# A change to a kernel

A Trainium2 kernel in Tile. Each change is traced through the code before it is run; then its result is given, and at the end why.

## The inputs

From the reference program:

~~~python
D_MODEL = 1024
BATCH = 1
SEQ = 256
DEPTH = 4
GRID_W = 64
CTX_LEN = 256
N_MIXERS = 3
N_GDN_LAYERS = (DEPTH + 2) // 3
N_LRU_LAYERS = (DEPTH + 1) // 3
N_HG_LAYERS = DEPTH // 3
EPS = 1e-6
CONV_W = 4
CONV_PAD = (2, 1)
FFN_HIDDEN = -(-(8 * D_MODEL) // (3 * 256)) * 256
GDN_HEADS = 8
GDN_DK = 128
GDN_DV = 128
GDN_CHUNK = 64
GDN_QKV = GDN_HEADS * (2 * GDN_DK + GDN_DV)
GDN_Z = GDN_HEADS * GDN_DV
GDN_IN = GDN_QKV + GDN_Z + 4 * GDN_HEADS
LRU_WIDTH = D_MODEL
LRU_BLOCKS = 8
LRU_BW = LRU_WIDTH // LRU_BLOCKS
LRU_C = 8.0
HG_HEADS = 8
HG_DK = 128
HG_DV = D_MODEL // HG_HEADS
HG_CHUNK = 64
HG_QK = HG_HEADS * HG_DK
HG_V = HG_HEADS * HG_DV
HG_IN = 3 * HG_QK + 2 * HG_V
kernel_name = 'hybrid_gdn_rglru_hgrn2_flow_block'
~~~

The reference program's inputs, by name, type and shape:

~~~text
x: float32 [1, 256, 1024]
c: float32 [1, 1024]
ctx: float32 [1, 256, 1024]
c_ctx: float32 [1024]
ada_w: float32 [4, 1024, 6144]
ada_b: float32 [4, 6144]
norm_mix: float32 [4, 1024]
norm_ffn: float32 [4, 1024]
norm_final: float32 [1024]
ffn_w1: float32 [4, 1024, 2816]
ffn_w3: float32 [4, 1024, 2816]
ffn_w2: float32 [4, 2816, 1024]
gdn_w_in: float32 [2, 1024, 4128]
gdn_conv: float32 [2, 4, 3072]
gdn_a_log: float32 [2, 2, 8]
gdn_dt_bias: float32 [2, 2, 8]
gdn_norm: float32 [2, 128]
gdn_w_out: float32 [2, 1024, 1024]
lru_w_in: float32 [1, 1024, 2048]
lru_conv_w: float32 [1, 4, 1024]
lru_conv_b: float32 [1, 1024]
lru_w_r: float32 [1, 2, 8, 128, 128]
lru_b_r: float32 [1, 2, 1024]
lru_w_i: float32 [1, 2, 8, 128, 128]
lru_b_i: float32 [1, 2, 1024]
lru_lambda: float32 [1, 2, 1024]
lru_w_out: float32 [1, 1024, 1024]
hg_w_in: float32 [1, 1024, 5120]
hg_lb_logits: float32 [4, 1024]
hg_norm: float32 [1, 128]
hg_w_out: float32 [1, 1024, 1024]
~~~

## The kernel

This version passes the check below. Parts that the changes do not touch are left out, as marked.

~~~python
import numpy as np
import concourse.bass as bass
from concourse import mybir
from concourse.masks import make_identity
F32 = mybir.dt.float32
F32R = mybir.dt.float32r
BF16 = mybir.dt.bfloat16
U32 = mybir.dt.uint32
AF = mybir.ActivationFunctionType
ALU = mybir.AluOpType
PSUM = bass.MemoryType.PSUM
DRAM = bass.MemoryType.DRAM
P = 128
KT = 8
T = 512
TC = 256
DEPTH = 4
NH = 8
HB = 22
EPS = 1e-6
GRID_W = 64
ROWS = 4
GROUPS = ((0, 8), (8, 8), (16, 6))
LRU_GROUPS = ((0, 1), (2, 3), (4, 5), (6, 7))
PRM = {}
# ... lines 26 to 38 left out
NP_ = _layout()
class Net:
    def __init__(self, tc, I, out, layers=(0, 1, 2, 3), dump=None):
        self.tc, self.nc, self.I, self.out = tc, tc.nc, I, out
        self.layers, self.dump = layers, dump
        self.serial, self.ph = 0, "c"
    def nm(self, s):
        self.serial += 1
        return f"{self.ph}_{s}_{self.serial}"
    AHEAD, AHEAD_RAW = 2, 4
# ... lines 49 to 71 left out
    def load(self, src, w, pool=None):
        t = (pool or self.p_raw).tile([P, 1024], F32, tag="raw", name=self.nm("raw"))
        self.nc.sync.dma_start(t[:, :w], src)
        return t
    def load2(self, src):
        t = (self.p_ada or self.p_raw).tile([P, 2, T], F32, tag="raw", name=self.nm("raw"))
        self.nc.sync.dma_start(t, src)
        return t
    def take(self, *key, ahead=None):
        assert self.wplan[self.wpos][0] == key[0] and self.wplan[self.wpos][1] == key[1:], (key, self.wplan[self.wpos])
        self.wpos += 1
        self.fetch(self.AHEAD if ahead is None else ahead)
        return self.wready.pop(0)
    def fetch(self, ahead=AHEAD):
        nc = self.nc
        n = len(self.wplan)
        while self.wsplit_at < min(n, self.wpos + ahead):
            while self.wload_at < min(n, self.wsplit_at + 1):
                self.wload()
            t, w = self.wraw.pop(0)
            hi = self.p_w.tile([P, 1024], F32R, tag="whi", name=self.nm("whi"))
            lo = self.p_w.tile([P, 1024], F32R, tag="wlo", name=self.nm("wlo"))
            if self.hi_dve:
                nc.vector.tensor_copy(hi[:, :w], t[:, :w])
            else:
                nc.scalar.activation(hi[:, :w], t[:, :w], AF.Copy)
            nc.vector.tensor_tensor(out=lo[:, :w], in0=t[:, :w], in1=hi[:, :w].bitcast(F32), op=ALU.subtract)
            self.wready.append((hi, lo))
            self.wsplit_at += 1
        while self.wload_at < min(n, self.wpos + self.AHEAD_RAW):
            self.wload()
    def wload(self):
        name, idx, w = self.wplan[self.wload_at]
        if name == "w2":
            i, m, k0 = idx
            src = self.I[name][i, m, :, k0 * P : k0 * P + w]
        else:
            src = self.I[name]
            for x in idx:
                src = src[x]
        self.wraw.append((self.load(src, w), w))
        self.wload_at += 1
    def prm(self, name, a=0, b=None):
        at, w = PRM[name]
        return self.prm_t[:, at + a : at + (w if b is None else b)]
    def split(self, hi, lo, src):
        nc = self.nc
        nc.scalar.activation(hi, src, AF.Copy)
        nc.vector.tensor_tensor(out=lo, in0=src, in1=hi.bitcast(F32), op=ALU.subtract)
    def ps(self, tag):
        pool = {"d": self.p_d, "m": self.p_m, "o": self.p_o}[tag]
        return pool.tile([P, T], F32, tag=tag, name=self.nm("ps" + tag))
    def bank(self):
        self.nbank += 1
        return self.ps("ddmmmm"[self.nbank % 6])
# ... lines 127 to 139 left out
    def dense2(self, k1, k2, hs, ps1, ps2):
        w1, w2 = self.take(*k1), self.take(*k2, ahead=1)
        for s in range(2):
            for w, ps in ((w1, ps1), (w2, ps2)):
                self.dense(w, hs, s * TC, (s + 1) * TC, ps)
        return ps1, ps2
    def gather(self, po):
        first = []
        def add(out, lhsT, rhs, stop):
            ins = self.nc.tensor.matmul(out, lhsT, rhs, start=not first, stop=stop, skip_group_check=True)
            if first:
                self.behind(ins, first[0])
            else:
                first.append(ins)
            return ins
        return add
    def tr(self, out, in_):
        k = in_.shape[0]
        self.nc.tensor.transpose(out, in_, self.ident[:k, :k])
    def sigmoid(self, out, in_):
        nc = self.nc
        nc.scalar.activation(out, in_, AF.Exp, scale=-1.0)
        nc.scalar.activation(out, out, AF.Ln, bias=1.0)
        nc.scalar.activation(out, out, AF.Exp, scale=-1.0)
    def consts(self, pool):
        nc = self.nc
        self.prm_t = pool.tile([P, NP_], F32, name="prm")
        nc.sync.dma_start(self.prm_t, self.I["prm"])
        self.sc = pool.tile([P, KT, 32], F32, name="silu_c")
        nc.vector.memset(self.sc, 0.0)
        self.log_exp()
        sg = pool.tile([P, 16], F32, name="sig_c")
# ... lines 172 to 175 left out
        self.pick = pool.tile([P, 2, 32], F32, name="pick")
# ... lines 177 to 179 left out
        self.ident = pool.tile([P, P], F32, name="ident")
        make_identity(nc, self.ident)
        self.ones = pool.tile([P, P], F32, name="ones")
        nc.vector.memset(self.ones, 1.0)
        self.eps = pool.tile([P, 1], F32, name="eps")
        nc.vector.memset(self.eps, EPS)
        self.qeps = pool.tile([P, 1], F32, name="qeps")
        nc.vector.memset(self.qeps, P * EPS * EPS)
        self.tri = []
        for d in range(2):
            self.tri.append(pool.tile([P, P], F32, name=f"tri{d}"))
            self.causal(self.tri[d], self.ones, d, P)
    def causal(self, out, in_, d, n, chunks=1, fill=0.0):
        s = 1 if d == 0 else -1
        pattern = [[s, n]] if chunks == 1 else [[0, chunks], [s, n]]
        self.nc.gpsimd.affine_select(out=out, in_=in_, pattern=pattern, compare_op=ALU.is_ge, fill=fill, base=0, channel_multiplier=-s)
    def ada(self, i, summed):
        nc = self.nc
        mod = self.p_mod.tile([P, 48, 2], F32, tag="mod", name=f"mod{i}")
        self.mod[i] = mod
        for g in range(3):
            ps = self.ps("o")
            load = lambda kt, a: self.load(self.I["ada"][i, kt * P : (kt + 1) * P, g * 2048 + a * 1024 : g * 2048 + (a + 1) * 1024], 1024, self.p_ada)
            if summed:
                acc = [[self.p_ada.tile([P, 1024], F32, tag=f"acc{a}{s}", bufs=1, name=self.nm("acc")) for s in range(2)] for a in range(2)]
                for a in range(2):
                    for kt in range(KT):
                        w = load(kt, a)
                        for s in range(2):
                            o, c = acc[a][s], self.sc[:, kt, s : s + 1]
                            if kt == 0:
                                ins = nc.vector.tensor_scalar_mul(o, w, c)
# ... lines 212 to 216 left out
                for s in range(2):
                    for j in range(4):
                        nc.tensor.matmul(ps[32 * j : 32 * j + 32, :], self.pick[:, s, :], acc[j // 2][s][:, (j % 2) * T : (j % 2 + 1) * T],
                                         start=(s == 0), stop=(s == 1), tile_position=(0, 32 * j), skip_group_check=True)
                self.ada_out(i, g, ps, range(4))
# ... lines 222 to 233 left out
    def ada_out(self, i, g, ps, js):
        nc = self.nc
        sb = self.p_mod.tile([P, T], F32, tag="adasb", bufs=2, name=self.nm("adasb"))
        tp = self.ps("o")
        if len(js) == 4:
            nc.scalar.copy(sb, ps)
        else:
            nc.gpsimd.memset(sb, 0.0)
            for j in js:
                nc.scalar.copy(sb[32 * j : 32 * j + 32, :], ps[32 * j : 32 * j + 32, :])
        for q in range(4):
            self.tr(tp[:, q * P : (q + 1) * P], sb[:, q * P : (q + 1) * P])
        step = js[1] - js[0]
        pick = slice(js[0], js[-1] + 1, step)
        nc.vector.tensor_tensor(
            out=self.mod[i][:, g * 16 : (g + 1) * 16, :].rearrange("p (j q) s -> p q j s", q=4)[:, :, pick],
            in0=tp.rearrange("p (q j r) -> p q j r", q=4, j=4)[:, :, pick, 0:2],
            in1=self.prm(f"ada{i}", g * 16, (g + 1) * 16).rearrange("p (j q) -> p q j", q=4)[:, :, pick].unsqueeze(3).to_broadcast([P, 4, len(js), 2]),
            op=ALU.add)
    def step_ada(self, n=1):
        for _ in range(min(n, self.ada_left)):
            next(self.ada_gen)
            self.ada_left -= 1
    def start_ada(self, i, summed):
        self.ada_gen, self.ada_left = self.ada(i, summed), 51 if summed else 54
    def stats_begin(self, pool, ahead_x=3):
        self.ahead_x = ahead_x
        self.np_ = pool
        self.acc = [pool.tile([P, TC], F32, name=self.nm("acc")) for _ in range(2)]
        self.sq = [None, None]
    def stats_add(self, n, s):
        nc = self.nc
        x = self.x[n][:, s * TC : (s + 1) * TC]
        if n == 0:
            nc.scalar.activation(self.acc[s], x, AF.Square)
            return
        sq = self.np_.tile([P, TC], F32, tag="sq", bufs=4, name=self.nm("sq"))
        nc.scalar.activation(sq, x, AF.Square)
        if n < KT - 1:
            nc.vector.tensor_tensor(out=self.acc[s], in0=self.acc[s], in1=sq, op=ALU.add)
        else:
            self.sq[s] = sq
    def rstd(self, s):
        nc = self.nc
        ps = self.ps("m")
        nc.tensor.matmul(ps[:, :TC], self.ones, self.acc[s], start=True, stop=False)
        nc.tensor.matmul(ps[:, :TC], self.ones, self.sq[s], start=False, stop=True)
        r = self.np_.tile([P, TC], F32, tag=f"r{s}", bufs=1, name=self.nm("r"))
        nc.scalar.activation(r, ps[:, :TC], AF.Ln, bias=self.eps, scale=1.0 / 1024)
        nc.scalar.activation(r, r, AF.Exp, scale=-0.5)
        return r
    def behind(self, ins, first):
        self.tc.add_manual_dep(ins.ins, first.ins.name, mybir.DependencyInfo(mybir.DependencyClass.NoSync, mybir.DependencyReason.DATA), reason="order")
    def log_exp(self, last=None):
        ins = self.nc.scalar.preload_act_table_set("natural_log_exp_and_others")
        self.tc.keep_in_program_order(ins)
        if last is not None:
            self.behind(ins, last)
    def norm_mod(self, i, which, s, perm, ks=range(KT), r=None):
# ... lines 293 to 296 left out
        A = pool.tile([P, KT], F32, name=self.nm("A"))
        a, b = ks[0], ks[-1] + 1
        nc.vector.scalar_tensor_tensor(out=A[:, a:b], in0=mod[:, m0 + 8 + a : m0 + 8 + b, s], scalar=1.0, in1=self.prm(f"{which}{i}", a, b), op0=ALU.add, op1=ALU.mult)
        if r is None:
            r = self.rstd(s)
        tok = slice(s * TC, (s + 1) * TC)
        p = s == 1 and perm
        view = (lambda t: t.rearrange("p (r c) -> p r c", r=ROWS)) if p else (lambda t: t)
        dst = (lambda t: t.rearrange("p (c r) -> p r c", r=ROWS)) if p else (lambda t: t)
        for k in ks:
            hi, lo = self.h[k]
            bias, scale = mod[:, m0 + k, s : s + 1], A[:, k : k + 1]
            xr = pool.tile([P, TC], F32, tag="xr", bufs=self.ahead_x, name=self.nm("xr"))
            (nc.gpsimd if k % 2 else nc.vector).tensor_tensor(out=xr, in0=self.x[k][:, tok], in1=r, op=ALU.mult)
            hf = pool.tile([P, TC], F32, tag="hf", bufs=3, name=self.nm("hf"))
            if k % 3 == 1:
                nc.vector.tensor_scalar(out=hf, in0=xr, scalar1=scale, scalar2=bias, op0=ALU.mult, op1=ALU.add)
            else:
                nc.scalar.activation(hf, xr, AF.Identity, bias=bias, scale=scale)
            nc.scalar.activation(dst(hi[:, tok]), view(hf), AF.Copy)
            nc.vector.tensor_tensor(out=dst(lo[:, tok]), in0=view(hf), in1=dst(hi[:, tok].bitcast(F32)), op=ALU.subtract)
    def resid(self, ps, i, m, n, ss, perm=False, stats=False):
        nc = self.nc
        for s in ss:
            a, b = s * TC, (s + 1) * TC
            o, src = self.x[n][:, a:b], ps[:, a:b]
            if s == 1 and perm:
                o = o.rearrange("p (r c) -> p r c", r=ROWS)
                src = src.rearrange("p (c r) -> p r c", r=ROWS)
            self.mark = nc.vector.scalar_tensor_tensor(out=o, in0=src, scalar=self.mod[i][:, m * 8 + n, s : s + 1], in1=o, op0=ALU.mult, op1=ALU.add)
            if stats:
                self.stats_add(n, s)
# ... lines 329 to 344 left out
    def out_proj(self, wname, j, i, hs, ctx, perm):
        self.ph = f"L{i}op"
        self.nbank = 4
        with self.tc.tile_pool(name=self.nm("norm"), bufs=1) as pool:
            self.stats_begin(pool)
            self.last_blocks(lambda n: (wname, j, n), hs, ctx,
                             lambda ps, n, ss: self.resid(ps, i, 2, n, ss, perm, True),
                             lambda s: self.norm_mod(i, "nffn", s, False))
    def ffn(self, i, ctx, after):
# ... lines 354 to 356 left out
        with self.tc.tile_pool(name=self.nm("ada"), bufs=2) as self.p_ada, self.tc.tile_pool(name=self.nm("ffn"), bufs=1) as pool:
# ... lines 358 to 360 left out
            def some_ada(slabs):
                due[0] += slabs * steps
                while due[0] >= 1:
                    due[0] -= 1
                    self.step_ada()
            def up(g):
                k0, n = GROUPS[g]
                for hb in range(k0, k0 + n):
# ... lines 369 to 374 left out
                    s = pool.tile([P, T], F32, tag="s1", bufs=2, name=self.nm("s1"))
                    self.silu_ins = nc.scalar.activation(s[:, t0:T], p1[:, t0:T], AF.Silu)
                    gf = pool.tile([P, T], F32, tag="gf", bufs=2, name=self.nm("gf"))
                    self.mark = nc.vector.tensor_tensor(out=gf[:, t0:T], in0=s[:, t0:T], in1=p3[:, t0:T], op=ALU.mult)
                    hi = pool.tile([P, T], F32R, tag="ghi", bufs=14, name=self.nm("ghi"))
                    lo = pool.tile([P, T], F32R, tag="glo", bufs=14, name=self.nm("glo"))
# ... lines 381 to 384 left out
            def down(g):
                k0, n = GROUPS[g]
                hs = [gs[k0 + b] for b in range(n)]
                ss = (0, 1) if ctx else (1,)
                if g == 2:
                    self.ph = f"L{i}d"
                    self.last_blocks(lambda m: ("w2", i, m, k0), hs, ctx, lambda ps, m, ss: self.resid(ps, i, 5, m, ss, False, True), after)
                    return
                for m in range(KT):
                    ps = self.dense(self.take("w2", i, m, k0), hs, t0, T, self.bank())
                    self.resid(ps, i, 5, m, ss)
                    some_ada(1)
            up(0)
            down(0)
            up(1)
            down(1)
            up(2)
            self.step_ada(100)
            self.p_ada = None
            self.log_exp(self.silu_ins)
            with self.tc.tile_pool(name=self.nm("norm"), bufs=1) as npool:
                self.stats_begin(npool)
                down(2)
    def conv(self, ps, acc, taps, bias=None, s0=0):
        nc = self.nc
        t0 = s0 * TC
        nc.scalar.activation(acc[:, t0:], ps[:, t0:], AF.Identity, scale=taps[2], bias=0.0 if bias is None else bias)
        a = acc.rearrange("p (s l) -> p s l", l=TC)[:, s0:]
        x = ps.rearrange("p (s l) -> p s l", l=TC)[:, s0:]
        for j in (1, 0, 3):
            d = j - 2
            lo, hi = max(0, -d), TC - max(0, d)
            nc.vector.scalar_tensor_tensor(out=a[:, :, lo:hi], in0=x[:, :, lo + d : hi + d], scalar=taps[j], in1=a[:, :, lo:hi], op0=ALU.mult, op1=ALU.add)
    def gdn(self, i, j, ctx, perm):
        nc, tc = self.nc, self.tc
        t0 = 0 if ctx else TC
        c0 = 0 if ctx else 2
        s0 = 0 if ctx else 1
        def proj(nb, a=0):
            ps = self.dense(self.take("w_gin", j, nb, ahead=0), self.h, a, T)
            due[0] += 1.5 if nb < 16 else 2
            while due[0] >= 1:
                due[0] -= 1
                self.step_ada()
            return ps
        due = [0.0]
        def taps(nb):
            at = PRM[f"conv{j}"][0]
            return [self.prm_t[:, at + 24 * tap + nb : at + 24 * tap + nb + 1] for tap in range(4)]
        def silu(p, x, a, tag="e"):
            e = p.tile([P, T], F32, tag=tag, bufs=2, name=self.nm("e"))
            self.sigmoid(e[:, a:], x[:, a:])
            nc.gpsimd.tensor_tensor(out=x[:, a:], in0=x[:, a:], in1=e[:, a:], op=ALU.mult)
            return e
        dr = {k: self.p_dram.tile(list(s), F32, tag=k, name=f"{k}{i}") for k, s in
              (("gd", (16, T)), ("pd", (16, P, T)), ("qd", (NH, P, T)), ("zd", (NH, P, T)), ("xd", (KT, P, T)))}
        if i == 0:
            dr["xd"] = [self.I["xin"][:, k, :] for k in range(KT)]
        else:
            for k in range(KT):
                nc.sync.dma_start(dr["xd"][k], self.x[k])
        vtok = self.x
        with tc.tile_pool(name=self.nm("gdn"), bufs=1) as gp:
            kT = [gp.tile([P, T], F32, name=self.nm("kT")) for _ in range(NH)]
            UN = [[gp.tile([P, 16, P], F32, tag=f"UN{grp}{d}", name=self.nm("UN")) for d in range(2)] for grp in range(2)]
            small = lambda n: gp.tile([P, 4, 16], F32, name=self.nm(n))
            g, beta, gc, egl, negegc, wk, gcb = (small(n) for n in ("g", "beta", "gc", "egl", "negegc", "wk", "gcb"))
            lnk, nk = (gp.tile([P, 4, NH], F32, name=self.nm(n)) for n in ("lnk", "nk"))
            self.ph = f"L{i}ab"
            with tc.tile_pool(name=self.nm("ab"), bufs=1) as p:
                tiny = lambda n: p.tile([P, 4, 16], F32, name=self.nm(n))
                wab, wk0 = self.take("w_gab", j), self.take("w_gin", j, 8, ahead=1)
                ps, k0 = self.ps("d"), self.ps("d")
                wq0 = self.take("w_gin", j, 0, ahead=1) if i == 0 else None
                q0 = self.ps("m") if wq0 else None
                first = [(n, bank, w, self.gather(bank)) for n, bank, w in ((64, ps, wab), (P, k0, wk0), (P, q0, wq0)) if w]
                for a, b, ks in ((0, TC, range(4)), (TC, T, range(4)), (0, T, range(4, 8))) if i == 0 else ((0, TC, range(8)), (TC, T, range(8))):
                    for n, bank, w, add in first:
                        for kt in ks:
                            wh, wl = (t[:, n * kt : n * kt + n] for t in w)
                            hh, hl = (t[:, a:b] for t in self.h[kt])
                            for m, (x, y) in enumerate(((wh, hh), (wl, hh), (wh, hl))):
                                ins = add(bank[:n, a:b], x, y, (b, kt, m) == (T, 7, 2))
                                if bank is q0 and a == 0 and kt == 0 and m == 0:
                                    self.behind(ins, self.ada_pe)
                ab = p.tile([64, T], F32, name=self.nm("ab"))
                nc.scalar.copy(ab, ps[0:64, :])
                tp = self.ps("m")
                for c in range(4):
                    self.tr(tp[:, c * 64 : (c + 1) * 64], ab[:, c * P : (c + 1) * P])
                tv = tp[:, :256].rearrange("p (c k) -> p c k", k=64)
                bc = lambda ap: ap.unsqueeze(1).to_broadcast([P, 4, 16])
                x, e, u, ln = tiny("x"), tiny("e"), tiny("u"), tiny("ln")
                nc.vector.tensor_tensor(out=x, in0=tv[:, :, 0:16], in1=bc(self.prm(f"dtb{j}")), op=ALU.add)
                nc.scalar.activation(beta, tv[:, :, 32:48], AF.Exp, scale=-1.0)
                nc.scalar.activation(gcb, beta, AF.Ln, bias=1.0)
                nc.scalar.activation(beta, gcb, AF.Exp, scale=-1.0)
                nc.scalar.activation(e, x, AF.Abs)
                nc.scalar.activation(e, e, AF.Exp, scale=-1.0)
                nc.vector.tensor_scalar_add(u, e, 1.0)
                nc.scalar.activation(ln, u, AF.Ln)
                nc.vector.scalar_tensor_tensor(out=u, in0=u, scalar=1.0, in1=e, op0=ALU.subtract, op1=ALU.subtract)
                nc.vector.tensor_tensor(out=ln, in0=ln, in1=u, op=ALU.subtract)
                nc.vector.scalar_tensor_tensor(out=x, in0=x, scalar=0.0, in1=ln, op0=ALU.max, op1=ALU.add)
                ea = p.tile([P, 16], F32, name=self.nm("ea"))
                nc.scalar.activation(ea, self.prm(f"alog{j}"), AF.Exp)
                nc.vector.scalar_tensor_tensor(out=g, in0=x, scalar=-1.0, in1=bc(ea), op0=ALU.mult, op1=ALU.mult)
                tp = self.ps("m")
                cv = tp[:, 0:64].rearrange("p (d c h) -> p d c h", d=2, c=4)
                for d in range(2):
                    nc.tensor.matmul(cv[:, d], self.tri[d], g[:, :, 8 * d : 8 * d + 8], start=True, stop=True)
                tl = self.ps("m")
                nc.tensor.matmul(tl[:, 0:64], self.ones, g.rearrange("p c k -> p (c k)"), start=True, stop=True)
                nc.vector.tensor_copy(gc.rearrange("p c (d h) -> p d c h", d=2), cv)
                nc.vector.tensor_tensor(out=gcb, in0=gcb, in1=gc, op=ALU.add)
                tg = self.ps("m")
                gT = p.tile([16, T], F32, name=self.nm("gT"))
                for c in range(4):
                    self.tr(tg[0:16, c * P : (c + 1) * P], gc[:, c, :])
                nc.vector.tensor_copy(gT, tg[0:16, :])
                nc.sync.dma_start(dr["gd"], gT)
                lv = tl[:, 0:64].rearrange("p (c k) -> p c k", c=4)
                nc.vector.tensor_tensor(out=x, in0=lv, in1=gc, op=ALU.subtract)
                nc.scalar.activation(egl, lv, AF.Exp)
                nc.scalar.activation(x, x, AF.Exp)
                nc.scalar.activation(e, gc, AF.Exp)
                nc.vector.tensor_scalar_mul(negegc, e, -1.0)
                nc.vector.tensor_tensor(out=wk, in0=beta, in1=x, op=ALU.mult)
            def gbc(pool, col, tag, bufs, a=0):
                t = pool.tile([P, T], F32, tag=tag, bufs=bufs, name=self.nm("gb"))
                nc.sync.dma_start(t[:, a:], dr["gd"][col : col + 1, a:].to_broadcast([P, T - a]))
                return t
            def head_kq(p, h):
                gbs = [gbc(p, 8 * d + h, f"gb{d}", 2) for d in range(2)]
                v = lambda t: t.rearrange("p (c k) -> p c k", k=P)
                self.ph = f"L{i}kq"
                ps = k0 if h == 0 else proj(8 + h)
                self.conv(ps, kT[h], taps(8 + h))
                self.fetch()
                e = silu(p, kT[h], 0)
                nc.scalar.activation(e, kT[h], AF.Square)
                yield
                self.ph = f"L{i}kq"
                ps = q0 if h == 0 and q0 else proj(h, t0)
                q = p.tile([P, T], F32, tag="q", bufs=2, name=self.nm("q"))
                self.conv(ps, q, taps(h), s0=s0)
                self.fetch()
                silu(p, q, t0, "z")
                nc.sync.dma_start(dr["qd"][h][:, t0:], q[:, t0:])
                yield
                self.ph = f"L{i}kq"
                ss = self.ps("o")
                for c in range(4):
                    nc.tensor.matmul(ss[:, c : c + 1], e[:, c * P : (c + 1) * P], self.ones[:, 0:1], start=True, stop=True)
                nc.scalar.activation(lnk[:, :, h], ss[:, 0:4], AF.Ln, bias=self.eps)
                gk = p.tile([P, 2, 4], F32, tag="gk", bufs=2, name=self.nm("gk"))
                nc.vector.tensor_tensor(out=gk, in0=gcb.rearrange("p c (d h) -> p h d c", d=2)[:, h], in1=lnk[:, :, h].unsqueeze(1).to_broadcast([P, 2, 4]), op=ALU.add)
                yield
                self.ph = f"L{i}kq"
                kk, kq = self.ps("m"), self.ps("m")
                for c in range(4):
                    sl = slice(c * P, (c + 1) * P)
                    nc.tensor.matmul(kk[:, sl], kT[h][:, sl], kT[h][:, sl], start=True, stop=True)
                for c in range(c0, 4):
                    sl = slice(c * P, (c + 1) * P)
                    nc.tensor.matmul(kq[:, sl], kT[h][:, sl], q[:, sl], start=True, stop=True)
                for d in range(2):
                    E = gbs[d]
                    (nc.vector, nc.gpsimd)[d].tensor_tensor(out=v(E), in0=v(E), in1=gk[:, d].unsqueeze(2).to_broadcast([P, 4, P]), op=ALU.subtract)
                    self.causal(v(E), v(E), d, P, 4, -1e30)
                    nc.scalar.activation(E, E, AF.Exp)
                for d in range(2):
                    E = gbs[d]
                    pt = p.tile([P, T], F32, tag=f"pt{d}", bufs=2, name=self.nm("pt"))
                    nc.vector.tensor_tensor(out=UN[h // 4][d][:, 4 * (h % 4) : 4 * (h % 4) + 4, :], in0=v(kk), in1=v(E), op=ALU.mult)
                    nc.vector.tensor_tensor(out=pt[:, t0:], in0=kq[:, t0:], in1=E[:, t0:], op=ALU.mult)
                    nc.sync.dma_start(dr["pd"][8 * d + h][:, t0:], pt[:, t0:])
                yield
            def key_lengths():
                self.ph = f"L{i}kq"
                nc.scalar.activation(nk, lnk, AF.Exp, scale=0.5)
                nc.scalar.activation(lnk, lnk, AF.Exp, scale=-1.0)
                nc.vector.tensor_tensor(out=wk.rearrange("p c (d h) -> p c d h", d=2), in0=wk.rearrange("p c (d h) -> p c d h", d=2),
                                        in1=lnk.unsqueeze(2).to_broadcast([P, 4, 2, 8]), op=ALU.mult)
            def head_v(p, h):
                self.ph = f"L{i}v"
                nb = 16 + h
                ps = proj(nb)
                acc = p.tile([P, T], F32, tag="acc", bufs=2, name=self.nm("vacc"))
                self.conv(ps, acc, taps(nb))
                self.fetch()
                silu(p, acc, 0)
                tp = self.ps("m")
                for c in range(4):
                    self.tr(tp[:, c * P : (c + 1) * P], acc[:, c * P : (c + 1) * P])
                nc.scalar.copy(vtok[h], tp)
                v = vtok[h].rearrange("p (c k) -> p c k", k=P)
                nc.gpsimd.tensor_tensor(out=v, in0=v, in1=nk[:, :, h : h + 1].to_broadcast([P, 4, P]), op=ALU.mult)
            def head_z(p, h):
                self.ph = f"L{i}z"
                ps = proj(24 + h, t0)
                z = p.tile([P, T], F32, tag="e", bufs=2, name=self.nm("z"))
                self.sigmoid(z[:, t0:], ps[:, t0:])
                nc.vector.tensor_tensor(out=z[:, t0:], in0=z[:, t0:], in1=ps[:, t0:], op=ALU.mult)
                self.fetch()
                nc.sync.dma_start(dr["zd"][h][:, t0:], z[:, t0:])
            with tc.tile_pool(name=self.nm("inv"), bufs=1) as ip, tc.tile_pool(name=self.nm("work"), bufs=1) as p:
                invs = [self.inverse(ip, UN[n], f"L{i}i", self.x[6:8]) for n in range(2)]
                def solve(n, last=1):
                    for inv in invs[: last + 1]:
                        while n and next(inv, None) is not None:
                            n -= 1
                before = iter(())
                left = 17
                for h in range(NH):
                    head = head_kq(p, h)
                    for st in range(2):
                        next(head)
                        next(before, None)
                        if (h, st) >= (4, 1):
                            n = min(left, 2 if st == 0 else 1)
                            left -= n
                            solve(n, 0)
                    before = head
                for _ in before:
                    pass
                key_lengths()
                one = {"v": head_v, "z": head_z}
                fill = self.gdn_fill()
                for f, h in fill[0]:
                    solve(4)
                    one[f](p, h)
                solve(1000, 0)
                def out_split(heads):
                    for h in heads:
                        self.split(hs[h][0][:, t0:], hs[h][1][:, t0:], kT[h][:, t0:])
                products = sum(len(f) for f in fill[1:])
                done = []
                for pr in range(4):
                    ch = self.chain(p, dr, gbc, (2 * pr, 2 * pr + 1), kT, vtok, UN, egl, negegc, wk, c0, t0, f"L{i}ch", j)
                    todo = list(fill[1 + pr])
                    for _ in ch:
# ... lines 627 to 634 left out
                    if pr == 1:
                        solve(1000)
                        o = [gp.tile([P, 4, T], F32R, tag=f"UN0{d}", name=self.nm("o")) for d in range(2)]
# ... lines 638 to 643 left out
    def gdn_fill(self):
        return (
            (("v", 0), ("v", 1), ("v", 2), ("z", 0)),
            (("v", 3), ("z", 1)),
            (("v", 4), ("v", 5), ("z", 2), ("z", 3)),
            (("v", 6), ("v", 7), ("z", 4), ("z", 5)),
            (("z", 6), ("z", 7)),
        )
    def inverse(self, ip, UN, ph, spare):
        nc = self.nc
        B = [slice(32 * b, 32 * b + 32) for b in range(4)]
        flat = lambda t: t.rearrange("p a b -> p (a b)")
        def t4(tag, shape=(32, 32)):
            self.ph = ph
            return ip.tile([P, *shape], F32, tag=tag, name=self.nm("i" + tag))
        nd, nd2 = t4("c"), t4("X", (16, 32))
        for b in range(4):
            nc.scalar.copy(nd2[B[b]], UN[1][B[b], :, B[b]])
            nc.scalar.copy(nd[B[b], :, 0:16].rearrange("p i u -> p u i"), UN[0][B[b], :, B[b]])
            yield 1
        nc.vector.transpose(nd[:, :, 16:32].rearrange("p j u -> p u j"), flat(nd2))
        L = t4("b")
        nc.vector.transpose(flat(L), flat(nd))
        W = t4("a")
        nc.gpsimd.memset(W, 0.0)
        nc.gpsimd.memset(flat(W)[:, 0 : 1024 : 33], 1.0)
        yield 1
        tmp = t4("tmp", (256, 1)).rearrange("p a b -> p (a b)")
        for k in range(31):
            r, c = 31 - k, k + 1
            tv = tmp[:, : r * c].rearrange("p (r c) -> p r c", c=c)
            nc.vector.tensor_tensor(out=tv, in0=L[:, k + 1 : 32, k : k + 1].to_broadcast([P, r, c]),
                                    in1=W[:, k : k + 1, 0:c].to_broadcast([P, r, c]), op=ALU.mult)
            nc.vector.tensor_tensor(out=W[:, k + 1 : 32, 0:c], in0=W[:, k + 1 : 32, 0:c], in1=tv, op=ALU.subtract)
            if k % 3 == 2:
                yield 1
# ... lines 680 to 682 left out
        U = [keep[:, :, 0:16], swap[:, :, 16:32]]
        Tr = [swap[:, :, 0:16], keep[:, :, 16:32]]
        yield 1
        for d in range(2):
            for b in range(4):
                nc.scalar.copy(UN[d][B[b], :, B[b]], U[d][B[b]].rearrange("p i u -> p u i"))
            yield 1
        pairs = (((0, 1), (2, 3)), ((1, 0), (3, 2)))
        T64 = [t.rearrange("p (n k) -> p n k", k=64) for t in spare]
        for t in spare:
            nc.gpsimd.memset(t, 0.0)
        mm = nc.tensor.matmul
        x32 = self.ps("m")
# ... lines 696 to 704 left out
        X = t4("X", (16, 32))
        nc.scalar.activation(flat(X), x32, AF.Copy, scale=-1.0)
        yield 1
        u32, tt = self.ps("m"), self.ps("m")
# ... lines 709 to 718 left out
        for d in range(2):
            for a, b in pairs[d]:
                nc.scalar.copy(UN[d][B[a], :, B[b]], uv[B[a], :, :])
            a, b = pairs[d][d]
            col = lambda blk: slice(32 * blk - 64 * d, 32 * blk - 64 * d + 32)
            for blk in (a, b):
                for qt in range(2):
                    nc.scalar.copy(T64[qt][B[blk], :, col(blk)], Tr[d][B[blk]].rearrange("p k u -> p u k")[:, 8 * qt : 8 * qt + 8])
            for qt in range(2):
                nc.scalar.copy(T64[qt][B[b], :, col(a)], tv[B[b], 8 * qt : 8 * qt + 8, :])
            yield 1
        lo, hi = slice(0, 64), slice(64, 128)
        for qt in range(2):
            x64 = self.ps("m")
# ... lines 733 to 737 left out
            X = t4("X", (8, 64))
            nc.scalar.activation(flat(X), x64, AF.Copy, scale=-1.0)
            yield 1
            u64 = self.ps("m")
            uv = u64.rearrange("p (u k) -> p u k", k=64)
            for n in range(8):
                u = 8 * qt + n
                mm(uv[lo, n, :], X[hi, n, :], UN[0][hi, u, hi], start=True, stop=True, tile_position=(64, 0))
                mm(uv[hi, n, :], X[lo, n, :], UN[1][lo, u, lo], start=True, stop=True, tile_position=(0, 64))
            qs = slice(8 * qt, 8 * qt + 8)
            nc.scalar.copy(UN[0][lo, qs, hi], uv[lo])
            nc.scalar.copy(UN[1][hi, qs, lo], uv[hi])
            yield 1
    def chain(self, p, dr, gbc, heads, kT, vtok, UN, egl, negegc, wk, c0, t0, ph, j):
# ... lines 752 to 754 left out
        def load(src, tag, bufs=2):
            t = p.tile([P, T], F32, tag=tag, bufs=bufs, name=self.nm(tag))
            nc.sync.dma_start(t[:, t0:], src[:, t0:])
            return t
        pt, qt, qq, ktok, po, add = {}, {}, {}, {}, {}, {}
        for h in heads:
            q = load(dr["qd"][h], "q")
            for d in range(2):
                pt[h, d] = load(dr["pd"][8 * d + h], f"pt{d}")
                gb = gbc(p, 8 * d + h, f"gb{d}", 2, t0)
                nc.scalar.activation(gb[:, t0:], gb[:, t0:], AF.Exp)
                nc.vector.tensor_tensor(out=gb[:, t0:], in0=gb[:, t0:], in1=q[:, t0:], op=ALU.mult)
                qt[h, d] = gb
            qq[h] = q
            nc.scalar.activation(q[:, t0:], q[:, t0:], AF.Square, scale=P * EPS ** 0.5)
            tp = self.ps("m")
            for c in range(4):
                self.tr(tp[:, c * P : (c + 1) * P], kT[h][:, c * P : (c + 1) * P])
            ktok[h] = p.tile([P, T], F32, tag="ktok", bufs=2, name=self.nm("ktok"))
            nc.scalar.copy(ktok[h], tp)
        yield 1
        self.ph = ph
# ... lines 777 to 781 left out
        S = {}
        tile = lambda tag, h, d: p.tile([P, P], F32, tag=f"{tag}{h % 2}{d}", name=self.nm(tag))
        for n in range(4):
            self.ph = ph
            sl, r = {}, {}
            for h, d in chains:
                c = orders[d][n]
                sl[h, d] = slice(c * P, (c + 1) * P)
            if n:
                ks = {}
                for h, d in chains:
                    ks[h, d] = self.ps("m")
                    mm(ks[h, d][:, :P], kT[h][:, sl[h, d]], S[h, d], start=True, stop=True)
                for h, d in chains:
                    r[h, d] = tile("ry", h, d)
                    nc.vector.scalar_tensor_tensor(out=r[h, d], in0=ks[h, d][:, :P], scalar=negegc[:, orders[d][n], 8 * d + h : 8 * d + h + 1],
                                                   in1=vtok[h][:, sl[h, d]], op0=ALU.mult, op1=ALU.add)
                for h, d in chains:
                    if orders[d][n] >= c0:
                        add[h](po[h][:, sl[h, d]], S[h, d], qt[h, d][:, sl[h, d]], False)
            else:
                for h, d in chains:
                    r[h, d] = vtok[h][:, sl[h, d]]
            yp = {}
            for h, d in chains:
# ... lines 807 to 809 left out
            for h, d in chains:
                c = orders[d][n]
                if n < 3:
                    y2[h, d] = tile("y2", h, d)
                    nc.scalar.activation(y2[h, d], yp[h, d][:, :P], AF.Copy, scale=wk[:, c, 8 * d + h : 8 * d + h + 1])
                if c >= c0:
                    y[h, d] = tile("ry", h, d)
                    nc.vector.tensor_copy(y[h, d], yp[h, d][:, :P])
            if n < 3:
                for h, d in chains:
                    sp = self.ps("m")
                    mm(sp[:, :P], ktok[h][:, sl[h, d]], y2[h, d], start=True, stop=True)
                    if n == 0:
                        S[h, d] = tile("S", h, d)
# ... lines 824 to 827 left out
            for h, d in chains:
                if orders[d][n] >= c0:
                    add[h](po[h][:, sl[h, d]], y[h, d], pt[h, d][:, sl[h, d]], d == 1)
            yield 1
        self.ph = ph
# ... lines 833 to 836 left out
    def head_norm(self, p, po, z, w, t0, out, qq=None):
        nc = self.nc
        sq = p.tile([P, T], F32, tag="osq", name=self.nm("osq"))
        nc.scalar.activation(sq[:, t0:T], po[:, t0:T], AF.Square)
        if qq is not None:
            nc.vector.tensor_tensor(out=sq[:, t0:T], in0=sq[:, t0:T], in1=qq[:, t0:T], op=ALU.add)
        ps = self.ps("m")
        nc.tensor.matmul(ps[:, t0:T], self.ones, sq[:, t0:T], start=True, stop=True)
        nc.scalar.activation(sq[:, t0:T], ps[:, t0:T], AF.Ln, bias=self.eps if qq is None else self.qeps, scale=1.0 / P)
        nc.scalar.activation(sq[:, t0:T], sq[:, t0:T], AF.Exp, scale=-0.5)
        nc.vector.tensor_tensor(out=sq[:, t0:T], in0=po[:, t0:T], in1=sq[:, t0:T], op=ALU.mult)
        nc.vector.scalar_tensor_tensor(out=out[:, t0:T], in0=sq[:, t0:T], scalar=w, in1=z[:, t0:T], op0=ALU.mult, op1=ALU.mult)
    def lru(self, i, perm):
        nc, tc = self.nc, self.tc
        self.ph = f"L{i}m"
        with tc.tile_pool(name=self.nm("lruh"), bufs=1) as hp:
            hs = [(hp.tile([P, T], F32R, name=self.nm("lhi")), hp.tile([P, T], F32R, name=self.nm("llo"))) for _ in range(KT)]
            with tc.tile_pool(name=self.nm("lru"), bufs=1) as p:
                sp, e, u, neg, pos = (p.tile([P, 16], F32, name=f"lam{k}") for k in range(5))
                lam = self.prm("lam")
                nc.scalar.activation(e, lam, AF.Abs)
                nc.scalar.activation(e, e, AF.Exp, scale=-1.0)
                nc.vector.tensor_scalar_add(u, e, 1.0)
                nc.scalar.activation(sp, u, AF.Ln)
                nc.vector.scalar_tensor_tensor(out=u, in0=u, scalar=1.0, in1=e, op0=ALU.subtract, op1=ALU.subtract)
                nc.vector.tensor_tensor(out=sp, in0=sp, in1=u, op=ALU.subtract)
                nc.vector.tensor_scalar(out=e, in0=lam, scalar1=-1.0, scalar2=0.0, op0=ALU.mult, op1=ALU.max)
                nc.vector.tensor_tensor(out=sp, in0=sp, in1=e, op=ALU.add)
                nc.vector.tensor_scalar_mul(neg, sp, -8.0)
                nc.vector.tensor_scalar_mul(pos, sp, 8.0)
                t2 = lambda tag, bufs, dt=F32: p.tile([P, T], dt, tag=tag, bufs=bufs, name=self.nm(tag))
# ... lines 868 to 872 left out
    def lru_blocks(self, i, t2, neg, pos, hs):
# ... lines 874 to 876 left out
        def x_products(blks):
            if blks[0] == 0:
                ps = self.dense2(("w_lin", 8), ("w_lin", 9), self.h, self.ps("d"), self.ps("d"))
            else:
                ps = [self.dense(self.take("w_lin", 8 + b), self.h) for b in blks]
            px.update(zip(blks, ps))
        def conv(b):
            xc[b] = t2("xc", 4)
            self.conv(px[b], xc[b], [self.prm("lcw", 8 * tap + b, 8 * tap + b + 1) for tap in range(4)], self.prm("lcb", b, b + 1))
            xs[b] = t2("xhi", 3, F32R), t2("xlo", 3, F32R)
            nc.vector.tensor_copy(xs[b][0], xc[b])
            nc.gpsimd.tensor_tensor(out=xs[b][1], in0=xc[b], in1=xs[b][0].bitcast(F32), op=ALU.subtract)
        def gate_products(blks):
            for b in blks:
                if b == 7:
                    continue
                pg[b] = self.dense(self.take("w_lin", b), self.h, ps=self.ps("o"))
        def gelu(b):
            gate[b] = t2("gate", 4)
            nc.scalar.activation(gate[b], pg[b], AF.Gelu_apprx_tanh)
        def root(b, d):
            nc.scalar.activation(tt[b, d], tt[b, d], AF.Ln)
            nc.scalar.activation(tt[b, d], tt[b, d], AF.Exp, scale=0.5)
        x_products(LRU_GROUPS[0])
        for b in LRU_GROUPS[0]:
            conv(b)
        gate_products(LRU_GROUPS[0])
        for n, blks in enumerate(LRU_GROUPS):
# ... lines 905 to 910 left out
            for b, d in bd:
                for which, store, bias in ((0, rr, "lbr"), (1, ii, "lbi")):
                    ps = self.ps("m")
                    at = 4 * (b % 2) + 2 * d + which
                    self.dense([w[:, at * P : (at + 1) * P] for w in wg], [xs[b]], ps=ps)
                    store[b, d] = t2(f"g{which}", 6)
                    nc.scalar.activation(store[b, d], ps, AF.Sigmoid, bias=self.prm(bias, 8 * d + b, 8 * d + b + 1))
                nc.gpsimd.tensor_tensor(out=ii[b, d], in0=ii[b, d], in1=xc[b], op=ALU.mult)
            for b, d in bd:
                tt[b, d] = t2("t", 6)
                nc.scalar.activation(tt[b, d], rr[b, d], AF.Tanh, scale=pos[:, 8 * d + b : 8 * d + b + 1])
            if after:
                x_products(after)
# ... lines 924 to 926 left out
            for b, d in bd:
                a = rr[b, d]
                nc.scalar.activation(a, a, AF.Exp, scale=neg[:, 8 * d + b : 8 * d + b + 1])
                a2 = t2("a2", 2)
                if after:
# ... lines 932 to 944 left out
            for b in blks:
                hd = []
                for d in range(2):
                    a, bb = rr[b, d], ii[b, d]
                    (nc.gpsimd if not after and d == 1 else nc.vector).tensor_tensor(out=bb, in0=bb, in1=tt[b, d], op=ALU.mult)
                    hh = tt[b, d]
                    if d == 0:
# ... lines 952 to 956 left out
                    hd.append(hh)
                (nc.gpsimd if after else nc.vector).tensor_tensor(out=hd[0], in0=hd[0], in1=hd[1], op=ALU.add)
                nc.vector.tensor_tensor(out=hd[0], in0=hd[0], in1=gate[b], op=ALU.mult)
                if after:
                    nc.vector.tensor_copy(hs[b][0], hd[0])
                else:
                    nc.scalar.copy(hs[b][0], hd[0])
                nc.vector.tensor_tensor(out=hs[b][1], in0=hd[0], in1=hs[b][0].bitcast(F32), op=ALU.subtract)
    def hgrn(self, i, perm):
        nc, tc = self.nc, self.tc
        self.ph = f"L{i}m"
        CH = 64
        mm = nc.tensor.matmul
        with tc.tile_pool(name=self.nm("hgh"), bufs=1) as hp:
            hs = [(hp.tile([P, T], F32R, name=self.nm("hhi")), hp.tile([P, T], F32R, name=self.nm("hlo"))) for _ in range(KT)]
            with tc.tile_pool(name=self.nm("hg"), bufs=1) as gp, tc.tile_pool(name=self.nm("hgt"), bufs=2) as p:
                lg = self.prm("lbl").rearrange("p (l b) -> p l b", l=4)
                mx, sm, lb, om, no = (gp.tile([P, 8], F32, name=f"hl{k}") for k in range(5))
                ex = gp.tile([P, 4, 8], F32, name="hex")
                nc.vector.tensor_tensor(out=mx, in0=lg[:, 0], in1=lg[:, 1], op=ALU.max)
                nc.vector.tensor_tensor(out=mx, in0=mx, in1=lg[:, 2], op=ALU.max)
                nc.vector.tensor_tensor(out=mx, in0=mx, in1=lg[:, 3], op=ALU.max)
                nc.vector.tensor_tensor(out=ex, in0=lg, in1=mx.unsqueeze(1).to_broadcast([P, 4, 8]), op=ALU.subtract)
                nc.scalar.activation(ex, ex, AF.Exp)
                nc.vector.tensor_tensor(out=lb, in0=ex[:, 1], in1=ex[:, 2], op=ALU.add)
                nc.vector.tensor_tensor(out=sm, in0=ex[:, 0], in1=lb, op=ALU.add)
# ... lines 983 to 988 left out
                for d in range(2):
                    t = gp.tile([P, T], F32, name=f"rm{d}")
                    nc.gpsimd.memset(t, 1.0)
                    nc.gpsimd.memset(t.rearrange("p (c l) -> p c l", l=CH)[:, :, 0 if d == 0 else CH - 1], 0.0)
                    rm.append(t)
                    m = gp.tile([P, CH], F32, name=f"hm{d}")
                    for half in range(2):
                        q = slice(64 * half, 64 * half + 64)
                        self.causal(m[q, :], self.ones[q, :CH], d, CH)
                    mask.append(m.bitcast(U32))
                AT = [[gp.tile([P, 4, P], F32, name=f"AT{d}{b}") for b in range(2)] for d in range(2)]
# ... lines 1000 to 1003 left out
                t2 = lambda tag, bufs=2: p.tile([P, T], F32, tag=tag, bufs=bufs, name=self.nm(tag))
                halves = [slice(0, 64), slice(64, 128)]
                def proj(nb):
                    return self.dense(self.take("w_hin", nb), self.h)
                def values(h):
# ... lines 1009 to 1019 left out
                    v = p.tile([P, 4, 256], F32, tag="vtok", name=self.nm("vtok"))
# ... lines 1021 to 1023 left out
                for h in range(NH):
# ... lines 1025 to 1045 left out
                    for d in range(2):
# ... lines 1047 to 1058 left out
                        dec = p.tile([P, 8, 2], F32, tag=f"dec{d}", name=self.nm("dec"))
# ... lines 1060 to 1078 left out
                        ktok = p.tile([P, 4, P], F32, tag="ktok", name=self.nm("ktok"))
                        nc.scalar.copy(ktok.rearrange("p c k -> p (c k)"), tp)
                        if d == 1:
                            both = p.tile([P, 4, P], F32, tag="both", bufs=1, name=self.nm("both"))
# ... lines 1083 to 1092 left out
                        for c in seq:
# ... lines 1094 to 1098 left out
                            new = p.tile([P, P], F32, tag=f"S{d}", bufs=7, name=self.nm("S"))
# ... lines 1100 to 1103 left out
                            S = new
# ... lines 1105 to 1111 left out
    def final(self):
        nc = self.nc
        self.ph = "fin"
        r = self.rstd(1)
        for k in range(KT):
            o = self.np_.tile([P, TC], F32, tag="xr", bufs=3, name=self.nm("o"))
            nc.vector.scalar_tensor_tensor(out=o, in0=self.x[k][:, TC:T], scalar=self.prm("nfin", k, k + 1), in1=r, op0=ALU.mult, op1=ALU.mult)
            nc.sync.dma_start(self.out[:, k, :], o)
    def mix_norm(self, i, s, *part):
        self.ph = f"L{i}n"
        self.norm_mod(i, "nmix", s, i % 2 == 1, *part)
    def run(self):
        nc, tc = self.nc, self.tc
        with (
            tc.tile_pool(name="const", bufs=1) as pc,
            tc.tile_pool(name="xh", bufs=1) as px,
            tc.tile_pool(name="raw", bufs=4) as self.p_raw,
            tc.tile_pool(name="w", bufs=3) as self.p_w,
            tc.tile_pool(name="mod", bufs=2) as self.p_mod,
            tc.tile_pool(name="dram", bufs=1, space=DRAM) as self.p_dram,
            tc.tile_pool(name="psd", bufs=2, space=PSUM) as self.p_d,
            tc.tile_pool(name="psm", bufs=4, space=PSUM) as self.p_m,
            tc.tile_pool(name="pso", bufs=2, space=PSUM) as self.p_o,
        ):
# ... lines 1136 to 1138 left out
            self.x = [px.tile([P, T], F32, name=f"x{k}") for k in range(KT)]
            self.h = [(px.tile([P, T], F32R, name=f"hhi{k}"), px.tile([P, T], F32R, name=f"hlo{k}")) for k in range(KT)]
# ... lines 1141 to 1144 left out
            with tc.tile_pool(name="norm0", bufs=1) as pool, tc.tile_pool(name="ada0", bufs=8) as self.p_ada:
# ... lines 1146 to 1171 left out
                def after(s):
                    if self.dump is not None and s == 1:
                        for k in range(KT):
                            nc.sync.dma_start(self.dump[i][:, k, :], self.x[k])
                    if n + 1 < len(self.layers):
                        self.mix_norm(self.layers[n + 1], s)
                    elif s == 1:
                        self.final()
                self.ffn(i, ctx, after)
def _cols(v):
    return np.asarray(v).reshape(-1, P).T
def _blocks(w):
    w = np.asarray(w)
    k, n = w.shape
    return np.ascontiguousarray(w.reshape(k // P, P, n // P, P).transpose(2, 1, 0, 3).reshape(n // P, P, k))
# ... lines 1187 to 1189 left out
    def put(name, v):
        at, w = PRM[name]
        assert v.shape[1] == w, name
        prm[:, at : at + w] = v
# ... lines 1194 to 1239 left out
def kernel(**inputs):
# ... lines 1241 to 1245 left out
    ins = {k: nc.dram_tensor(f"in_{k}", v.shape, F32, kind="ExternalInput").ap() for k, v in arrays.items()}
    out = nc.dram_tensor("out_0", (P, KT, TC), F32, kind="ExternalOutput").ap()
# ... lines 1248 to 1253 left out
~~~

## The check

Each version is built for the chip and then run in the instruction-level simulator with its race detector on. The run must end, and the outputs must be finite and agree with the reference within bounds. A version can fail by a data race, a semaphore race, a deadlock, NaN or inf, wrong values, a read of memory that it has not written, or a refusal by the build. The simulator fills memory that was never written with NaN and refuses most reads of bytes that still belong to an earlier tile. Tile gives a tile its slot at its first write; tiles of one tag take their slots in the order in which the code first writes them, while other ready work may be reordered; a deadlock over slots is found when the kernel is built.

## Change 1, to the kernel above

~~~diff
--- before.py
+++ after.py
@@ -431,10 +431,10 @@
         def taps(nb):
             at = PRM[f"conv{j}"][0]
             return [self.prm_t[:, at + 24 * tap + nb : at + 24 * tap + nb + 1] for tap in range(4)]
-        def silu(p, x, a, tag="e"):
+        def silu(p, x, a, tag="e", on=nc.gpsimd):
             e = p.tile([P, T], F32, tag=tag, bufs=2, name=self.nm("e"))
             self.sigmoid(e[:, a:], x[:, a:])
-            nc.gpsimd.tensor_tensor(out=x[:, a:], in0=x[:, a:], in1=e[:, a:], op=ALU.mult)
+            on.tensor_tensor(out=x[:, a:], in0=x[:, a:], in1=e[:, a:], op=ALU.mult)
             return e
         dr = {k: self.p_dram.tile(list(s), F32, tag=k, name=f"{k}{i}") for k, s in
               (("gd", (16, T)), ("pd", (16, P, T)), ("qd", (NH, P, T)), ("zd", (NH, P, T)), ("xd", (KT, P, T)))}
@@ -538,7 +538,7 @@
                     nc.tensor.matmul(ss[:, c : c + 1], e[:, c * P : (c + 1) * P], self.ones[:, 0:1], start=True, stop=True)
                 nc.scalar.activation(lnk[:, :, h], ss[:, 0:4], AF.Ln, bias=self.eps)
                 gk = p.tile([P, 2, 4], F32, tag="gk", bufs=2, name=self.nm("gk"))
-                nc.vector.tensor_tensor(out=gk, in0=gcb.rearrange("p c (d h) -> p h d c", d=2)[:, h], in1=lnk[:, :, h].unsqueeze(1).to_broadcast([P, 2, 4]), op=ALU.add)
+                nc.vector.scalar_tensor_tensor(out=gk, in0=gcb.rearrange("p c (d h) -> p h d c", d=2)[:, h], scalar=-1.0, in1=lnk[:, :, h].unsqueeze(1).to_broadcast([P, 2, 4]), op0=ALU.mult, op1=ALU.subtract)
                 yield
                 self.ph = f"L{i}kq"
                 kk, kq = self.ps("m"), self.ps("m")
@@ -550,9 +550,9 @@
                     nc.tensor.matmul(kq[:, sl], kT[h][:, sl], q[:, sl], start=True, stop=True)
                 for d in range(2):
                     E = gbs[d]
-                    (nc.vector, nc.gpsimd)[d].tensor_tensor(out=v(E), in0=v(E), in1=gk[:, d].unsqueeze(2).to_broadcast([P, 4, P]), op=ALU.subtract)
                     self.causal(v(E), v(E), d, P, 4, -1e30)
-                    nc.scalar.activation(E, E, AF.Exp)
+                    for c in range(4):
+                        nc.scalar.activation(v(E)[:, c], v(E)[:, c], AF.Exp, bias=gk[:, d, c : c + 1])
                 for d in range(2):
                     E = gbs[d]
                     pt = p.tile([P, T], F32, tag=f"pt{d}", bufs=2, name=self.nm("pt"))
@@ -573,13 +573,13 @@
                 acc = p.tile([P, T], F32, tag="acc", bufs=2, name=self.nm("vacc"))
                 self.conv(ps, acc, taps(nb))
                 self.fetch()
-                silu(p, acc, 0)
+                silu(p, acc, 0, on=nc.vector)
                 tp = self.ps("m")
                 for c in range(4):
                     self.tr(tp[:, c * P : (c + 1) * P], acc[:, c * P : (c + 1) * P])
-                nc.scalar.copy(vtok[h], tp)
-                v = vtok[h].rearrange("p (c k) -> p c k", k=P)
-                nc.gpsimd.tensor_tensor(out=v, in0=v, in1=nk[:, :, h : h + 1].to_broadcast([P, 4, P]), op=ALU.mult)
+                for c in range(4):
+                    sl = slice(c * P, (c + 1) * P)
+                    nc.scalar.activation(vtok[h][:, sl], tp[:, sl], AF.Copy, scale=nk[:, c, h : h + 1])
             def head_z(p, h):
                 self.ph = f"L{i}z"
                 ps = proj(24 + h, t0)
~~~

### Trace

1. The diff, in order.
 - `silu` gains a parameter `on=nc.gpsimd`; its final multiply `x = x*e` runs on `on`.
 - In `head_kq`, third stage, `gk` [P,2,4] (tag `gk`, bufs 2) is now `(gcb * -1.0) - lnk` instead of `gcb + lnk`.
 - In `head_kq`, fourth stage, the Vector/GpSimd subtract of `gk` from `E` (tags `gb0`, `gb1`) is removed. `self.causal` now works on the raw `E`, and one Exp over 512 columns becomes four Exps over 128 columns with `bias=gk[:, d, c : c + 1]`.
 - In `head_v`, `silu` runs its multiply on Vector. The copy of `tp` (tag `m`) into `vtok[h]` plus the GpSimd multiply by `nk` becomes four ScalarE copies with `scale=nk[:, c, h : h + 1]`.

2. The default `on=nc.gpsimd` is evaluated when `gdn` reaches the `def`. `nc, tc = self.nc, self.tc` is the first line of `gdn`, so the name exists. The callers are `silu(p, kT[h], 0)`, `silu(p, q, t0, "z")` and `silu(p, acc, 0, on=nc.vector)`. In the second, `"z"` is the fourth positional argument and still binds to `tag`. Only `head_v` moves engine.

3. Is the Vector multiply in `head_v` legal and ordered? `acc` and `e` are [P,512] F32 SBUF tiles starting at partition 0, so both inputs start in one quadrant and no mixed-quadrant case arises. `acc` is written by ScalarE and then Vector in `conv`, and `e` by three ScalarE activations in `sigmoid`. The output equals in0 element by element. Tile records the read of `e` after its last Exp and places that wait. The transposes that follow read `acc` and depend on the new writer. The e-slot is released by Vector instead of GpSimd, with the same place in code order. Nothing remains open there.

4. Sign and operand order of `gk`. The existing line `scalar_tensor_tensor(out=u, in0=u, scalar=1.0, in1=e, op0=ALU.subtract, op1=ALU.subtract)` computes (u-1)-e, the rounding error of 1+e, so the form is (in0 op0 scalar) op1 in1. The new line gives (-gcb)-lnk = -(gcb+lnk). Negation is exact, so the value is the old `gk` with its sign flipped, bit for bit. Shapes: `gcb` rearranged to `p h d c` and indexed at h is [P,2,4]; `lnk[:, :, h]` is [P,4], broadcast to [P,2,4]; the output is [P,2,4]. All three are in SBUF.

5. Does the moved mask change the result? Formerly: E - gk, fill -1e30 where masked, Exp. Now: raw E, fill -1e30 where masked, Exp of E + (-gk).
 - Kept entry: ScalarE computes fma(x, scale, bias) with scale 1, so x - gk is rounded once, as the Vector subtract did.
 - Masked entry: -1e30 plus a bias of ordinary size stays at about -1e30, finite, and Exp gives 0 as before.
 The large positive differences that the mask exists to hide never reach Exp, because the select precedes it. Could the bias be infinite? `lnk` is Ln of a sum of squares plus 1e-6, so it is bounded below near -14. `gcb` is a softplus-like Ln plus the decay sum, unchanged from before. No NaN path appears.

6. Indices of the four Exps. `v(E)` is `p (c k)` with k=128, so for c=0 the slice is columns 0..127, for c=2 columns 256..383, and for c=3 columns 384..511. The old subtract used `gk[:, d].unsqueeze(2).to_broadcast([P, 4, P])`, where block c received `gk[:, d, c]`. The bias `gk[:, d, c : c + 1]` is [P,1] F32 with exactly that value. For d=0, c=0 it is element 0 of the row; for d=1, c=3 it is element 7. The four slices cover all 512 columns once.

7. Who orders the raw `E`? `gbc(p, 8 * d + h, f"gb{d}", 2)` has a=0, so the DMA writes `t[:, 0:]`, all 512 columns, from `dr["gd"]`. The first reader is now `affine_select` on GpSimd for both directions. The removed subtract took with it the wait on that DMA and the wait on `gk`. Tile derives both again from accesses: the select waits on the DMA, and each Exp waits on the select and on the Vector write of `gk` through its bias operand. Is a bias operand tracked? `norm_mod` passes `A`, freshly written by Vector, as `scale=scale` and `mod` as `bias` in the same kind of call, and those are computed operands rather than constants. In-place select was already used on the same view.

8. GpSimd neighbours. For d=1 the old pair, subtract then select, both on GpSimd, is gone. The two selects now touch different tiles, `gb0` and `gb1`, with core-local partitions. There is no cross-core read.

9. Slots of `gk`. Head 0's `gk` is first written in stage 3, run by `next(before, None)` while head 1 is in stage 1, and is read in stage 4 after head 1's stage 2. Head 1's `gk` takes the other slot. Head 2's `gk` needs head 0's slot, whose last readers are now the ScalarE Exps of head 0's stage 4, written earlier in the code. The last head, 7, is drained by `for _ in before`. Every release precedes the allocation that needs it, so no cycle forms. The `gb` slots, two per direction, are still released by the `UN` and `pt` products.

10. `head_v` scaling. `nk` is [P,4,8], written by `nc.scalar.activation(nk, lnk, AF.Exp, scale=0.5)` in `key_lengths()`, called before the first entry of `fill[0]`. The old multiply gave block c of `vtok[h]` the factor `nk[:, c, h]`; the new one uses `nk[:, c, h : h + 1]` over columns c*128..c*128+127. Tokens are on partitions after the transposes, so a per-partition scale is the right axis. Is Copy with a pointer scale accepted? `chain` already has `nc.scalar.activation(y2[h, d], yp[h, d][:, :P], AF.Copy, scale=wk[:, c, ...])`, reading PSUM into SBUF with the same operand kinds. Writer and reader of `nk` are both ScalarE instructions, and Tile tracks that pair.

11. PSUM and the spare tiles. `tp` is read by ScalarE alone, four times, after the transposes; the Tile slot holds its bank until the last read. `vtok[6]` and `vtok[7]` are `self.x[6:8]`, the scratch of `inverse`. `fill[3]` holds ("v",6) and ("v",7), and it belongs to pr=2, after `solve(1000)` under `if pr == 1`. That placement is untouched. Part of the `for _ in ch` body is left out, but its printed schedule tables do not change.

12. Tables and space. Copy is filler in every set and Exp is in `natural_log_exp_and_others`, so no function outside the loaded set is added. No tile is added or enlarged.

13. Weighing. No fault was found. The riskiest access is the Exp with the `gk` bias after an in-place select on unshifted values; it is closed by `self.causal(v(E), v(E), d, P, 4, -1e30)` standing before the Exps, by the exact sign flip of step 4 and by the block match of step 6. The forecast is a pass, with small residual risk in left-out lines.

Verdict before the run: it passes the check (chance of passing: 94 in 100).

### Result

The version passed the check. It also gave the right result on a Trainium2 chip.

## Why change 1 passed

A near version produced NaN or inf:

~~~text
NonfiniteError: dt.float32@L0ab_gb_133_625_set:[[512, 128], [1, 128]]_acted has 85 nonfinite elements, 0.518798828125%
~~~

From that version to this one:

~~~diff
--- before.py
+++ after.py
@@ -551,7 +551,7 @@
                 for d in range(2):
                     E = gbs[d]
+                    self.causal(v(E), v(E), d, P, 4, -1e30)
                     for c in range(4):
                         nc.scalar.activation(v(E)[:, c], v(E)[:, c], AF.Exp, bias=gk[:, d, c : c + 1])
-                    self.causal(v(E), v(E), d, P, 4)
                 for d in range(2):
                     E = gbs[d]
~~~

The riskiest place is the Exp over the decay differences. With `gk` now `-(gcb + lnk)` passed as `bias`, ScalarE evaluates exp(E + gk) on raw `E` holding the running log-decay. In masked positions that difference can be large and positive. `self.causal(v(E), v(E), d, P, 4, -1e30)` stands before the four Exps, so those positions hold -1e30; an ordinary bias cannot lift that, and Exp gives 0.

The near version called `self.causal(v(E), v(E), d, P, 4)` after the Exps, with the default fill 0.0. Masked positions were exponentiated unguarded. Its message names a `gb` tile with 85 nonfinite elements, 0.518798828125%. 85/16384 is exactly that share, and 16384 = 128 × 128 is one `v(E)[:, c]` block, the output of one Exp. Overflow to inf there is the likely event. The later select would have overwritten masked entries with 0.0, but the check counts NaN or inf on the way. The deciding rule comes from the check's text and the message; the mask order comes from the code.

Elsewhere, `gk[:, d, c : c + 1]` and `nk[:, c, h : h + 1]` give each 128-column block the value the old broadcasts gave.

The trace in hindsight. The forecast was right. Step 5 decided it: the select precedes Exp, so the masked differences never reach it. Steps 4 and 6 carry the sign and the block match; recounted, `gk` elements 0 and 7 and columns 256..383 and 384..511 hold. Step 11 rests partly on the left-out body of `for _ in ch`, and says so; its printed part holds, since `fill[3]` is reached at pr = 2. The pass on simulator and chip settles the doubts of steps 7 and 10 for this kernel: `gk` as a computed bias and `nk` as a Copy scale gave right values. The near version ran only up to its message; its final values and a chip run are not run.

To carry over. When a subtract is folded into the bias of an Exp over masked differences, check that the mask with a large negative fill still comes before the Exp, since a zero fill afterwards leaves inf in the intermediate tile.
